# Rescheduled opening of the encoder block: the RMS sum of squares, the interleaving of weight-split units with the S5 parameter arithmetic on VectorE, and the S5 power tables

A Trainium2 kernel in raw Bass, reviewed for correctness before it was run.

## The reference

~~~python
import math
import jax, jax.numpy as jnp
from jax import lax
import numpy as np
D_MODEL = 2048
BATCH = 1
SEQ = 256
DEPTH = 1
N_META = 16
GRID_W = 64
ROW_WIN = 8
COL_WIN = 16
NA_HEAD_DIM = 64
NA_WIDTH = D_MODEL // 2
NA_HEADS = NA_WIDTH // NA_HEAD_DIM
SSM_WIDTH = D_MODEL // 2
SSM_GROUP = 16
SSM_GROUPS = SSM_WIDTH // SSM_GROUP
SSM_STATE = 64
DT_MIN = 1e-3
DT_MAX = 1e-1
D_FF = ((8 * D_MODEL // 3 + 255) // 256) * 256
CONV_W = 3
RMS_EPS = 1e-6
IN_SPLITS = [NA_WIDTH, 2 * NA_WIDTH, 3 * NA_WIDTH, 3 * NA_WIDTH + SSM_WIDTH,
             3 * NA_WIDTH + SSM_WIDTH + D_MODEL]
IN_COLS = 3 * NA_WIDTH + SSM_WIDTH + 2 * D_MODEL
kernel_name = "hybrid_natten_s5_convffn_encoder"
def rms_norm(x, g):
    xf = x.astype(jnp.float32)
    y = xf * lax.rsqrt(jnp.mean(xf * xf, axis=-1, keepdims=True) + RMS_EPS)
    return (y * g.astype(jnp.float32)).astype(x.dtype)
def neighbourhood_attention(q, k, v, rpb):
    b, L, h, dh = q.shape
    rows = (L - N_META) // GRID_W
    kr = min(ROW_WIN, rows)
    scale = dh ** -0.5
    qm, km, vm = q[:, :N_META], k[:, :N_META], v[:, :N_META]
    qg = q[:, N_META:].reshape(b, rows, GRID_W, h, dh)
    kg = k[:, N_META:].reshape(b, rows, GRID_W, h, dh)
    vg = v[:, N_META:].reshape(b, rows, GRID_W, h, dh)
    s_m = jnp.einsum('bqhd,bkhd->bhqk', qm, km).astype(jnp.float32) * scale
    p_m = jax.nn.softmax(s_m, axis=-1).astype(v.dtype)
    o_m = jnp.einsum('bhqk,bkhd->bqhd', p_m, vm)
    r_idx = jnp.arange(rows)
    row_start = jnp.clip(r_idx - kr // 2, 0, rows - kr)
    dr = row_start[:, None] + jnp.arange(kr)[None] - r_idx[:, None] + (ROW_WIN - 1)
    c_idx = jnp.arange(GRID_W)
    col_start = jnp.clip(c_idx - COL_WIN // 2, 0, GRID_W - COL_WIN)
    col_keys = col_start[:, None] + jnp.arange(COL_WIN)[None]
    dc = col_keys - c_idx[:, None] + (COL_WIN - 1)
    def row_block(args):
        q_r, r0, dr_r = args
        k_rows = lax.dynamic_slice_in_dim(kg, r0, kr, axis=1)
        v_rows = lax.dynamic_slice_in_dim(vg, r0, kr, axis=1)
        k_win = k_rows[:, :, col_keys]
        v_win = v_rows[:, :, col_keys]
        bias = rpb[:, dr_r[:, None, None], dc[None]]
        s_loc = (jnp.einsum('bchd,bicjhd->bhcij', q_r, k_win).astype(jnp.float32) * scale
                 + jnp.transpose(bias, (0, 2, 1, 3))[None].astype(jnp.float32))
        s_loc = s_loc.reshape(b, h, GRID_W, kr * COL_WIN)
        s_meta = jnp.einsum('bchd,bmhd->bhcm', q_r, km).astype(jnp.float32) * scale
        p = jax.nn.softmax(jnp.concatenate([s_loc, s_meta], axis=-1), axis=-1).astype(v.dtype)
        p_loc = p[..., :kr * COL_WIN].reshape(b, h, GRID_W, kr, COL_WIN)
        p_meta = p[..., kr * COL_WIN:]
        return (jnp.einsum('bhcij,bicjhd->bchd', p_loc, v_win)
                + jnp.einsum('bhcm,bmhd->bchd', p_meta, vm))
    o_g = lax.map(row_block, (jnp.moveaxis(qg, 1, 0), row_start, dr))
    o_g = jnp.moveaxis(o_g, 0, 1).reshape(b, rows * GRID_W, h, dh)
    return jnp.concatenate([o_m, o_g], axis=1)
def _ssm_combine(left, right):
    a_l, b_l = left
    a_r, b_r = right
    return a_r * a_l, a_r * b_l + b_r
def s5_direction(u, lam_re, lam_im, log_step, b_re, b_im, c_re, c_im, reverse):
    f32 = jnp.float32
    lam = lax.complex(lam_re.astype(f32), lam_im.astype(f32))
    step = jnp.exp(log_step.astype(f32))[:, None]
    lam_bar = jnp.exp(lam * step)
    b_mat = lax.complex(b_re.astype(f32), b_im.astype(f32))
    b_bar = ((lam_bar - 1.0) / lam)[..., None] * b_mat
    bu = jnp.einsum('blgc,gnc->blgn', u.astype(jnp.complex64), b_bar)
    a = jnp.broadcast_to(lam_bar, bu.shape)
    _, states = lax.associative_scan(_ssm_combine, (a, bu), axis=1, reverse=reverse)
    c_mat = lax.complex(c_re.astype(f32), c_im.astype(f32))
    return jnp.real(jnp.einsum('blgn,gcn->blgc', states, c_mat))
def s5_branch(u, lam_re, lam_im, log_step, b_re, b_im, c_re, c_im, d_skip, w_glu):
    b, L, _ = u.shape
    ug = u.astype(jnp.float32).reshape(b, L, SSM_GROUPS, SSM_GROUP)
    y = (s5_direction(ug, lam_re[0], lam_im[0], log_step[0], b_re[0], b_im[0], c_re[0], c_im[0], False)
         + s5_direction(ug, lam_re[1], lam_im[1], log_step[1], b_re[1], b_im[1], c_re[1], c_im[1], True)
         + ug * d_skip.astype(jnp.float32).reshape(SSM_GROUPS, SSM_GROUP))
    y = jax.nn.gelu(y.reshape(b, L, SSM_WIDTH).astype(u.dtype))
    return y * jax.nn.sigmoid(y @ w_glu)
def conv_gated_ffn(h, w_up, conv_w, conv_b, w_down):
    a, g = jnp.split(h @ w_up, 2, axis=-1)
    ap = jnp.pad(a, ((0, 0), (1, 1), (0, 0)))
    a = ap[:, :-2] * conv_w[0] + ap[:, 1:-1] * conv_w[1] + ap[:, 2:] * conv_w[2] + conv_b
    return (jax.nn.gelu(a) * g) @ w_down
def setup_inputs(seed: int = 0) -> dict:
    key = jax.random.key(seed)
    ks = jax.random.split(key, 24)
    f32 = jnp.float32
    G, N, C = SSM_GROUPS, SSM_STATE, SSM_GROUP
    def nrm(k, shape, scale):
        return jax.random.normal(k, shape, f32) * scale
    n_idx = jnp.arange(N, dtype=f32)
    lam_re = -0.5 + 0.01 * jax.random.normal(ks[5], (DEPTH, 2, G, N), f32)
    lam_im = math.pi * n_idx + 0.01 * jax.random.normal(ks[6], (DEPTH, 2, G, N), f32)
    log_step = jax.random.uniform(ks[7], (DEPTH, 2, G), f32, math.log(DT_MIN), math.log(DT_MAX))
    b_scale = (2.0 * C) ** -0.5
    c_scale = (2.0 * N) ** -0.5
    return {
        "x": nrm(ks[0], (BATCH, SEQ, D_MODEL), 1.0),
        "meta_tokens": nrm(ks[1], (N_META, D_MODEL), 1.0),
        "norm1_g": 1.0 + nrm(ks[2], (DEPTH, D_MODEL), 0.02),
        "w_in": nrm(ks[3], (DEPTH, D_MODEL, IN_COLS), D_MODEL ** -0.5),
        "na_rpb": nrm(ks[4], (DEPTH, NA_HEADS, 2 * ROW_WIN - 1, 2 * COL_WIN - 1), 0.02),
        "ssm_lam_re": lam_re,
        "ssm_lam_im": lam_im,
        "ssm_log_step": log_step,
        "ssm_b_re": nrm(ks[8], (DEPTH, 2, G, N, C), b_scale),
        "ssm_b_im": nrm(ks[9], (DEPTH, 2, G, N, C), b_scale),
        "ssm_c_re": nrm(ks[10], (DEPTH, 2, G, C, N), c_scale),
        "ssm_c_im": nrm(ks[11], (DEPTH, 2, G, C, N), c_scale),
        "ssm_d": nrm(ks[12], (DEPTH, SSM_WIDTH), 1.0),
        "w_glu": nrm(ks[13], (DEPTH, SSM_WIDTH, SSM_WIDTH), SSM_WIDTH ** -0.5),
        "w_proj_na": nrm(ks[14], (DEPTH, NA_WIDTH, D_MODEL), NA_WIDTH ** -0.5),
        "w_proj_ssm": nrm(ks[15], (DEPTH, SSM_WIDTH, D_MODEL), SSM_WIDTH ** -0.5),
        "w_out": nrm(ks[16], (DEPTH, D_MODEL, D_MODEL), D_MODEL ** -0.5),
        "norm2_g": 1.0 + nrm(ks[17], (DEPTH, D_MODEL), 0.02),
        "w_up": nrm(ks[18], (DEPTH, D_MODEL, 2 * D_FF), D_MODEL ** -0.5),
        "conv_w": nrm(ks[19], (DEPTH, CONV_W, D_FF), CONV_W ** -0.5),
        "conv_b": nrm(ks[20], (DEPTH, D_FF), 0.01),
        "w_down": nrm(ks[21], (DEPTH, D_FF, D_MODEL), D_FF ** -0.5),
        "final_g": 1.0 + nrm(ks[22], (D_MODEL,), 0.02),
    }
def reference(x, meta_tokens, norm1_g, w_in, na_rpb, ssm_lam_re, ssm_lam_im, ssm_log_step,
              ssm_b_re, ssm_b_im, ssm_c_re, ssm_c_im, ssm_d, w_glu, w_proj_na, w_proj_ssm,
              w_out, norm2_g, w_up, conv_w, conv_b, w_down, final_g):
    b = x.shape[0]
    meta = jnp.broadcast_to(meta_tokens.astype(x.dtype)[None], (b, N_META, D_MODEL))
    h = jnp.concatenate([meta, x], axis=1)
    L = h.shape[1]
    for l in range(DEPTH):
        hn = rms_norm(h, norm1_g[l])
        q, k, v, u, g_na, g_ssm = jnp.split(hn @ w_in[l], IN_SPLITS, axis=-1)
        q = q.reshape(b, L, NA_HEADS, NA_HEAD_DIM)
        k = k.reshape(b, L, NA_HEADS, NA_HEAD_DIM)
        v = v.reshape(b, L, NA_HEADS, NA_HEAD_DIM)
        y_na = neighbourhood_attention(q, k, v, na_rpb[l]).reshape(b, L, NA_WIDTH) @ w_proj_na[l]
        y_ssm = s5_branch(u, ssm_lam_re[l], ssm_lam_im[l], ssm_log_step[l], ssm_b_re[l],
                          ssm_b_im[l], ssm_c_re[l], ssm_c_im[l], ssm_d[l], w_glu[l]) @ w_proj_ssm[l]
        mixed = jax.nn.sigmoid(g_na) * y_na + jax.nn.sigmoid(g_ssm) * y_ssm
        h = h + mixed @ w_out[l]
        h = h + conv_gated_ffn(rms_norm(h, norm2_g[l]), w_up[l], conv_w[l], conv_b[l], w_down[l])
    h = rms_norm(h, final_g)
    return h[:, N_META:]
_drawn_inputs = setup_inputs
def setup_inputs(seed=0):
    import zlib
    import numpy as np
    out = dict(_drawn_inputs(seed))
    spreads = {}
    factors = {'norm1_g': 8.0,
     'na_rpb': 23.808,
     'ssm_lam_re': 64.0,
     'ssm_lam_im': 27.286,
     'ssm_log_step': 25.911,
     'ssm_b_re': 39.76,
     'ssm_b_im': 39.432,
     'ssm_c_re': 39.392,
     'ssm_c_im': 39.568,
     'norm2_g': 3.647,
     'conv_b': 23.946,
     'final_g': 7.971}
    for name, (base, spread) in spreads.items():
        noise = np.random.default_rng([zlib.crc32(name.encode()), seed]).standard_normal(out[name].shape)
        drawn = base * np.exp(spread * noise) if base else spread * noise
        out[name] = __import__('jax').numpy.asarray(drawn.astype(out[name].dtype))
    for name, factor in factors.items():
        out[name] = (out[name] * factor).astype(out[name].dtype)
    return out
~~~

## The kernel before

This version passed the check below.

Parts that the change does not touch are left out, as marked.

~~~python
import math
from contextlib import ExitStack
import numpy as np
import concourse.bass as bass
from concourse import mybir
D_MODEL = 2048
SEQ = 256
N_META = 16
GRID_W = 64
ROW_WIN = 8
COL_WIN = 16
DH = 64
HEADS = (D_MODEL // 2) // DH
HALF = D_MODEL // 2
GROUP = 16
GROUPS = HALF // GROUP
STATE = 64
D_FF = ((8 * D_MODEL // 3 + 255) // 256) * 256
EPS = 1e-6
SEED = 4
CONV_W = 3
DIRS = 2
P = 128
L = N_META + SEQ
LIVE = N_META - 2
NL = L - LIVE
KT = D_MODEL // P
KH = HALF // P
FT = D_FF // P
DEPTH = 4
UNIT = 1024
CB = 256
HB = 512
UKT = UNIT // CB
X_PARTS = ((0, 2), (2, 4), (4, 8), (8, 12), (12, 16))
G_SCAN = 6
G_SSM = 2
G_ATT = 2 * KT // 2 - G_SCAN - G_SSM
CHUNK = 4
NCH = L // CHUNK
PAIRS = GROUPS // 2
GSLOTS = 3
WSLOTS = 2
PB = P // (2 * GROUP)
TG = P // GROUP
LAGS = 2 * CHUNK - 1
GRID_ROWS = SEQ // GRID_W
SCALE = DH ** -0.5
MASKED = -1e30
RPB_COLS = 2 * COL_WIN - 1
QCOLS = GRID_W // 2
KCOLS = QCOLS + COL_WIN // 2
KSTEP = GRID_W - KCOLS
WK = N_META + GRID_ROWS * KCOLS
NB = WK - P
TWO_PI_HI = 6.28125
TWO_PI_MID = 0.0019350051879882812
TWO_PI_LO = 2 * math.pi - TWO_PI_HI - TWO_PI_MID
ROUND = 1.5 * 2 ** 23
PI_BELOW = 3.1415925
def encoder_block(nc, tokens, gain_cols, ssm_params, skip_cols, conv_cols, b_rows, c_rows, near_bias, w_in, w_glu,
                  w_proj_na, w_proj_ssm, w_out, w_up, w_down, final_g, out):
    F = mybir.dt.float32
    R = mybir.dt.float32r
    ACT = mybir.ActivationFunctionType
    ALU = mybir.AluOpType
    AX = mybir.AxisListType
    ds = bass.ds
    q_d = nc.dram_tensor("q_scratch", [KH, P, SEQ], F, kind="Internal").ap()
    k_d = nc.dram_tensor("k_scratch", [KH, P, 2 * WK], F, kind="Internal").ap()
    v_d = nc.dram_tensor("v_scratch", [2, WK, HALF], F, kind="Internal").ap()
    u_d = nc.dram_tensor("u_scratch", [KH, P, CHUNK, NCH], F, kind="Internal").ap()
    y_d = nc.dram_tensor("y_scratch", [KH, PB, 2, CHUNK, GROUP, NCH], F, kind="Internal").ap()
    ctx = ExitStack()
    with ctx:
        def sem(name):
            return ctx.enter_context(nc.semaphore(name))
# ... lines 78 to 110 left out
        X = at("scan_states", 0, [P, NCH + 1, DIRS * GROUPS])
# ... lines 112 to 138 left out
        WT = at("w_tr", 108032, [P, DIRS, PB, P])
# ... lines 140 to 155 left out
        S = at("scores", 80128, [P, 4, WK])
        bm = at("bias_reach", 83456, [P, 4, WK])
        PA = at("probs_t", 97664, [P, 4 * P])
# ... lines 159 to 179 left out
        ps = ctx.enter_context(nc.psum_tensor("ps", [P, 8, 512], F))
# ... lines 181 to 284 left out
        U_U, U_V, U_K, U_Q, U_G = 0, 16, 32, 48, 64
        U_GLU = U_G + 64
        U_PROJ = U_GLU + 8
        U_OUT = U_PROJ + 32
        U_UP = U_OUT + 32
        U_DOWN = U_UP + 4 * FT
        U_END = U_DOWN + 2 * FT
        ITERS_IN = 2
        GLU_BANKS = (4, 5, 0, 1, 2, 3, 6, 7)
        U_BANKS = (0, 2, 4, 2)
        def kblock(w, col, kq):
            return w[kq * UKT * P:(kq + 1) * UKT * P, ds(col, CB)].rearrange("(t p) c -> p t c", p=P)
        def slot(ring, k):
            return ring[:, k % DEPTH, :]
        def window(tile, h):
            return tile[:, :, WK * h + N_META:WK * (h + 1)].rearrange("p m (r c) -> p m r c", c=KCOLS)
        def window_of(tokens, h):
            return tokens.rearrange("p m (r c) -> p m r c", c=GRID_W)[:, :, :, KSTEP * h:KSTEP * h + KCOLS]
        def window_source(bank, h):
            return window_of(ps[:, bank:bank + 2, N_META:L], h)
        def window_meta(tile):
            return tile.rearrange("p m (h w) -> p m h w", h=2)[:, :, :, 0:N_META]
        def window_meta_source(bank):
# ... lines 308 to 323 left out
        def _(sp):
            def x_load(n):
                first, last = X_PARTS[n]
                sp.dma_start(x0T[:, first:last, :], tokens[:, first:last, :]).then_inc(s_x[n], 16)
            def load(base_u, k, src):
                if isinstance(base_u, int) and base_u + k < DEPTH:
                    pass
                else:
                    sp.wait_ge(s_lo, base_u + (k - DEPTH + 1))
                dst = slot(raw, k)
                if len(src.shape) == 3:
                    dst = dst.rearrange("p (t c) -> p t c", t=src.shape[1])
                sp.dma_start(dst, src).then_inc(s_raw[k % DEPTH], 16)
            def load_in(first, col0, i, units=range(8)):
                for k in units:
                    load(first + 8 * i, k, kblock(w_in[0], i * (2 * CB) + (col0 + (k // 4) * CB), k % 4))
# ... lines 340 to 353 left out
            first_load(7)
            sp.dma_start(prm[:, 0:3, :], ssm_params).then_inc(s_par, 16)
            sp.dma_start(dcol[:, :], skip_cols).then_inc(s_par, 16)
            sp.dma_start(cvw[:, :], conv_cols).then_inc(s_par, 16)
# ... lines 358 to 366 left out
            for k in range(8):
                load_in(U_U, 3 * HALF, 1, (k,))
                if k == 4:
                    sp.wait_ge(s_nl, KT + SEED)
                    sp.wait_ge(s_xsq, 4)
                if k >= 4:
                    table_load(0, k - 4)
# ... lines 374 to 447 left out
            sp.wait_ge(s_out, 64)
        def hi_unit(act, base_u, k):
            act.wait_ge(s_raw[k % DEPTH], base_u * 4 + 16 * (k // DEPTH + 1))
            if not (isinstance(base_u, int) and base_u + k < DEPTH):
                act.wait_ge(s_used, base_u + (k - DEPTH + 1))
            act.activation(slot(whi, k), slot(raw, k), ACT.Copy).then_inc(s_hi, 1)
        def lo_unit(pool, base_u, k):
            pool.wait_ge(s_hi, base_u + (k + 1))
            pool.tensor_tensor(slot(wlo, k), slot(raw, k), slot(whi, k).bitcast(F), ALU.subtract).then_inc(s_lo, 1)
        def split_loop(eng, unit, first, iters, per):
            with eng.Fori(0, iters) as i:
# ... lines 459 to 461 left out
        def _(pool):
# ... lines 463 to 514 left out
            for b in range(G_ATT):
                for n in range(4):
                    lo_unit(pool, U_G + DEPTH + 4 * (G_SCAN + G_SSM + b), n)
                    if n == 0 and b + 1 < G_ATT:
                        bias_reach(b + 1)
            for k in range(8):
# ... lines 521 to 526 left out
        def _(act):
            for seeded in (s_ge, s_vtd, s_vcp):
                act.sem_inc(seeded, SEED)
            act.dma_start(gains[:, :], gain_cols).then_inc(s_gain, 16)
            def norm_root(which, n):
                act.wait_ge(s_var, which + 1)
                act.activation(rstd[:, 0:n], rstd[:, 0:n], ACT.Sqrt).then_inc(s_sd, 1)
            def root_table():
                act.drain()
                act.activation(stat[:, 0, 0:1], ones[:, 0:1], ACT.Sqrt)
            act.wait_ge(s_const, 1)
            root_table()
            act.wait_ge(s_gain, 16)
            def x_hi(n):
                act.wait_ge(s_x[n], 16)
                for k in range(*X_PARTS[n]):
                    act.activation(hnh[:, k, :], x0T[:, k, :], ACT.Copy, scale=gains[:, k:k + 1]).then_inc(s_nh, 1)
            def x_square(q):
                if q >= 2:
                    act.wait_ge(s_xss, q - 1)
                act.activation(xsq[q % 2][:, :, :], x0T[:, 4 * q:4 * (q + 1), :], ACT.Square).then_inc(s_xsq, 1)
            hi_unit(act, U_U, 0)
            x_hi(0)
            x_hi(1)
            hi_unit(act, U_U, 1)
            for q in range(1, 4):
                x_hi(q + 1)
                hi_unit(act, U_U, 2 * q)
                hi_unit(act, U_U, 2 * q + 1)
            x_square(0)
            x_square(1)
            for q in range(2, 4):
                hi_unit(act, U_U, 6 + q)
                x_square(q)
            for k in range(10, 12):
                hi_unit(act, U_U, k)
            def u_store(n):
                act.wait_ge(s_u, n + 1)
                act.dma_start(u_d[2 * n:2 * n + 2, :, :, :].rearrange("k p j c -> p k (j c)"),
                              un[:, 2 * n:2 * n + 2, :, :].rearrange("p k j c -> p k (j c)")).then_inc(s_ust, 16)
            v = lambda n: prm[:, n, :]
            hi_unit(act, U_U, 12)
            norm_root(0, L)
            hi_unit(act, U_U, 13)
            u_store(0)
            act.wait_ge(s_par, 48)
            act.activation(v(3), v(2), ACT.Exp).then_inc(s_pa, 1)
            hi_unit(act, U_U, 14)
            u_store(1)
            act.wait_ge(s_pcp, 1)
            act.activation(v(6), v(4), ACT.Exp).then_inc(s_pa, 1)
            hi_unit(act, U_U, 15)
            act.wait_ge(s_pcp, 2)
            act.activation(v(8), v(7), ACT.Sin)
            act.activation(v(9), v(7), ACT.Sin, scale=0.5).then_inc(s_pa, 1)
            hi_unit(act, U_U, 16)
            u_store(2)
            for k in range(17, 20):
                hi_unit(act, U_U, k)
            u_store(3)
            act.wait_ge(s_tsp, 1)
# ... lines 588 to 654 left out
            def q_copy(n):
# ... lines 656 to 658 left out
                for m in range(2):
                    act.activation(stg[:, n % 2, m, 0:SEQ].rearrange("p (t r c) -> p t r c", t=2, c=QCOLS),
                                   by_query(ps[:, banks + m, 2:NL]), ACT.Copy)
                act.activation(qm[:, 2 * n:2 * n + 2, :], ps[:, banks:banks + 2, 0:2], ACT.Copy).then_inc(s_qev, 1)
                act.wait_ge(s_qev, n + 1)
                for m in range(2):
                    act.dma_start(q_d[2 * n + m, :, :], stg[:, n % 2, m, 0:SEQ]).then_inc(s_kst[n % 2], 16)
            def gate_copy(n):
                act.wait_ge(s_used, U_G + 4 * (n + 1))
                banks = 2 * ((n + 1) % 2)
                act.activation(gate_na[:, 2 * n:2 * n + 2, :], ps[:, banks:banks + 2, 0:NL], ACT.Copy).then_inc(s_ga, 1)
            for n in range(4):
                for k in range(4):
# ... lines 672 to 760 left out
            for i in range(4):
                for k in range(2):
# ... lines 763 to 765 left out
                    for m in range(2):
                        tile = 4 * i + (2 * k + m)
                        act.activation(hnh[:, ds(tile, 1), 0:NL].rearrange("p k n -> p (k n)"),
                                       xT[:, ds(tile, 1), LIVE:L].rearrange("p k n -> p (k n)"), ACT.Copy,
                                       scale=gains[:, ds(tile + KT, 1)]).then_inc(s_nh, 1)
                    for m in range(2):
                        tile = 4 * i + (2 * k + m)
                        if tile >= 2:
                            act.wait_ge(s_sqa, tile - 1)
                        act.activation(sq[:, m, 0:NL], xT[:, ds(tile, 1), LIVE:L].rearrange("p k n -> p (k n)"),
                                       ACT.Square).then_inc(s_sq, 1)
            root_table()
            def up_blocks(i, first):
# ... lines 779 to 807 left out
            def token_sum(t, h, c, nth):
                act.wait_ge(s_h2, nth)
                cols = slice(h * HALF + c * HB, h * HALF + (c + 1) * HB)
                act.activation(sqt[:, c, :], htok[:, t, cols], ACT.Square,
                               accum_out=fin[:, 0, 4 * t + 2 * h + c:4 * t + 2 * h + c + 1]).then_inc(s_sum, 1)
                act.drain()
# ... lines 814 to 827 left out
        def _(dve):
            for seeded in (s_nl, s_g, s_nm, s_al, s_mx, s_h1, s_fm, s_fl):
                dve.sem_inc(seeded, SEED)
            def lo(unit):
                lo_unit(dve, U_U, unit)
            def x_lo(k):
                dve.wait_ge(s_nh, k + 1)
                dve.scalar_tensor_tensor(out=hnl[:, k, :], in0=x0T[:, k, :], scalar=gains[:, k:k + 1],
                                         in1=hnh[:, k, :].bitcast(F), op0=ALU.mult, op1=ALU.subtract).then_inc(s_nl, 1)
            lo(0)
            for k in range(4):
                x_lo(k)
            lo(1)
            for q in range(1, 4):
                for k in range(4 * q, 4 * (q + 1)):
                    x_lo(k)
                lo(2 * q)
                lo(2 * q + 1)
            for q in range(4):
                dve.wait_ge(s_xsq, q + 1)
                tile = dve.reduce_sum(sq[:, min(q, 1), :], xsq[q % 2][:, :, :].rearrange("p k t -> p t k"), AX.X)
                if q:
                    dve.drain()
                    tile = dve.tensor_tensor(sq[:, 0, :], sq[:, 0, :], sq[:, 1, :], ALU.add)
                tile.then_inc(s_xss, 1)
                dve.drain()
                if q:
                    lo(7 + q)
            def gate_block(gate, f, two_banks):
                dve.tensor_tensor(gate[:, f:f + 2, :], two_banks,
                                  rstd[:, LIVE:L].unsqueeze(1).to_broadcast([P, 2, NL]), ALU.mult).then_inc(s_g, 1)
            def u_block(n):
                dve.wait_ge(s_used, U_U + max(4 * (n + 1), 7 + n))
                bank = U_BANKS[n]
                src = ps[:, bank:bank + 2, 0:L].rearrange("p k (c j) -> p k j c", j=CHUNK)
                by = rstd[:, :].rearrange("p (c j) -> p j c", j=CHUNK).unsqueeze(1).to_broadcast([P, 2, CHUNK, NCH])
                dve.tensor_tensor(un[:, 2 * n:2 * n + 2, :, :], src, by, ALU.mult).then_inc(s_u, 1)
            def k_block(n):
                dve.wait_ge(s_used, U_K + 4 * (n + 1))
                if n > 1:
                    dve.wait_ge(s_kst[n % 2], 32 * (n // 2))
# ... lines 869 to 875 left out
            def norm(which, n):
                dve.wait_ge(s_ss, which + 1)
                dve.tensor_scalar(rstd[:, 0:n], ps[:, 6, 0:n], 1.0 / D_MODEL, EPS, ALU.mult, ALU.add).then_inc(s_var, 1)
                dve.wait_ge(s_sd, which + 1)
                dve.reciprocal(rstd[:, 0:n], rstd[:, 0:n])
                dve.drain()
            v = lambda n: prm[:, n, :]
            def mul(o, a, b):
                dve.tensor_tensor(o, a, b, ALU.mult)
            def cmul(o, a, b, t):
                mul(t[0], a[0], b[0])
                mul(t[1], a[1], b[1])
                mul(t[2], a[0], b[1])
                mul(t[3], a[1], b[0])
                dve.drain()
                dve.tensor_tensor(o[0], t[0], t[1], ALU.subtract)
                dve.tensor_tensor(o[1], t[2], t[3], ALU.add)
                dve.drain()
            tmp = [v(n) for n in (11, 12, 13, 14)]
            a1 = (pw[:, 1, 0, :], pw[:, 1, 1, :])
            a2 = (pw[:, 2, 0, :], pw[:, 2, 1, :])
            for h in range(2):
                dve.memset(sgm[64 * h:64 * h + 64, 0:1], 2.0 * h - 1.0)
                dve.memset(sgm[64 * h:64 * h + 64, 1:2], 1.0 - 2.0 * h)
            norm(0, L)
            lo(11)
            u_block(0)
            dve.tensor_copy(prs[0:1, :].rearrange("p (h w) -> p h w", h=2)[:, :, 0:N_META],
                            rstd[0:1, 0:N_META].unsqueeze(1).to_broadcast([1, 2, N_META]))
            for h in range(2):
                dve.tensor_copy(window(prs[0:1, :].unsqueeze(1), h), window_of(rstd[0:1, N_META:L].unsqueeze(1), h))
            dve.tensor_copy(prq[0:1, 0:SEQ].rearrange("p (t r c) -> p t r c", t=2, c=QCOLS), by_query(rstd[0:1, N_META:L]))
            dve.tensor_copy(prq[0:1, SEQ:SEQ + 2], rstd[0:1, LIVE:N_META]).then_inc(s_rows, 1)
            u_block(1)
            dve.wait_ge(s_par, 48)
            lo(12)
            lo(13)
            dve.wait_ge(s_pa, 1)
            mul(v(4), v(0), v(3))
            mul(v(5), v(1), v(3))
            dve.drain()
            dve.tensor_scalar(v(10), v(5), 1.0 / (2 * math.pi), ROUND, ALU.mult, ALU.add).then_inc(s_pcp, 1)
            dve.drain()
            dve.tensor_scalar(v(10), v(10), ROUND, None, ALU.subtract)
            for c in (TWO_PI_HI, TWO_PI_MID, TWO_PI_LO):
                dve.drain()
                dve.scalar_tensor_tensor(out=v(5), in0=v(10), scalar=-c, in1=v(5), op0=ALU.mult, op1=ALU.add)
            dve.drain()
            dve.tensor_scalar(v(7), v(5), PI_BELOW, -PI_BELOW, ALU.min, ALU.max).then_inc(s_pcp, 1)
            u_block(2)
            lo(14)
            lo(15)
            dve.wait_ge(s_ptp, 1)
            dve.tensor_copy(tsp[:, 0:2], ps[:, 7, 0:2])
            dve.tensor_copy(tsp[0:NB, 2:4], ps[0:NB, 7, 2:4])
            dve.tensor_scalar(qsc[:, 0:2], ps[:, 7, 4:6], SCALE, None, ALU.mult)
            dve.tensor_scalar(qsc[0:2, 2:3], ps[0:2, 7, 6:7], SCALE, None, ALU.mult).then_inc(s_tsp, 1)
            lo(16)
            dve.wait_ge(s_pa, 3)
            mul(v(10), v(9), v(9))
            dve.drain()
            dve.tensor_scalar(v(10), v(10), -2.0, 1.0, ALU.mult, ALU.add)
            dve.drain()
            mul(a1[0], v(6), v(10))
            mul(a1[1], v(6), v(8))
            dve.drain()
            cmul(a2, a1, a1, tmp)
            lo(17)
            u_block(3)
            cmul((pw[:, 3, 0, :], pw[:, 3, 1, :]), a2, a1, tmp)
            cmul((pw[:, 4, 0, :], pw[:, 4, 1, :]), a2, a2, tmp)
            lo(18)
            dve.tensor_scalar(v(15), a1[0], 1.0, None, ALU.subtract)
            mul(v(16), v(0), v(0))
            mul(v(17), v(1), v(1))
            dve.drain()
            dve.tensor_tensor(v(16), v(16), v(17), ALU.add)
            mul(v(18), v(15), v(0))
            mul(v(19), a1[1], v(1))
            mul(v(20), a1[1], v(0))
            mul(v(21), v(15), v(1))
            dve.drain()
            dve.reciprocal(v(16), v(16))
            dve.tensor_tensor(v(18), v(18), v(19), ALU.add)
            dve.tensor_tensor(v(20), v(20), v(21), ALU.subtract)
            dve.drain()
            lo(19)
            mul(gq[:, 0, 0, :], v(18), v(16))
            mul(gq[:, 0, 1, :], v(20), v(16))
            dve.drain()
            three = [P, CHUNK - 1, P]
            q_re = gq[:, 0, 0, :].unsqueeze(1).to_broadcast(three)
            q_im = gq[:, 0, 1, :].unsqueeze(1).to_broadcast(three)
            cmul((gq[:, 1:CHUNK, 0, :], gq[:, 1:CHUNK, 1, :]), (pw[:, 1:CHUNK, 0, :], pw[:, 1:CHUNK, 1, :]), (q_re, q_im),
                 [prm[:, n:n + 3, :] for n in (0, 3, 6, 9)])
            lo(20)
            for d in range(DIRS):
                dq = slice(d * GROUPS, (d + 1) * GROUPS)
                kin = pw[:, 1:CHUNK + 1, :, dq] if d else pw[:, CHUNK:0:-1, :, dq]
                kout = gq[:, CHUNK - 1::-1, :, dq] if d else gq[:, :, :, dq]
                dve.tensor_copy(pwW1[:, dq, :], kin[:, :, 0, :].rearrange("p k q -> p q k"))
                dve.tensor_scalar(pwW2[:, dq, :], kin[:, :, 1, :].rearrange("p k q -> p q k"), sgm[:, 0:1], None, ALU.mult)
                dve.tensor_scalar(pwG1[:, dq, :], kout[:, :, 0, :].rearrange("p k q -> p q k"), sgm[:, 1:2], None, ALU.mult)
                dve.tensor_scalar(pwG2[:, dq, :], kout[:, :, 1, :].rearrange("p k q -> p q k"), -1.0, None, ALU.mult)
            lo(21)
            dve.tensor_copy(aa[:, 0, :], pw[:, CHUNK, 0, :])
            dve.tensor_scalar(aa[:, 1, :], pw[:, CHUNK, 1, :], sgm[:, 1:2], None, ALU.mult)
            dve.drain()
            dve.memset(X[:, 0, :], 0.0).then_inc(s_pd, 1)
            shape = [P, DIRS, TG, CHUNK, GROUP]
            def by_tile(table, t):
                return table[:, :, :].rearrange("p (d t e) c -> p d t e c", d=DIRS, t=KH)[:, :, t, :, :]
            def matrices(dst, pa, ta, pb, tb, t):
                o = dst.rearrange("p d e (j c) -> p d e j c", c=GROUP)
                u = t1[:, :, :, :].rearrange("p d e (j c) -> p d e j c", c=GROUP)
                for d in range(DIRS):
                    mul(o[:, d], by_tile(pa, t)[:, d].unsqueeze(3).to_broadcast(shape[:1] + shape[2:]),
                        by_tile(ta, t)[:, d].unsqueeze(2).to_broadcast(shape[:1] + shape[2:]))
                    mul(u[:, d], by_tile(pb, t)[:, d].unsqueeze(3).to_broadcast(shape[:1] + shape[2:]),
                        by_tile(tb, t)[:, d].unsqueeze(2).to_broadcast(shape[:1] + shape[2:]))
                dve.drain()
                return dve.tensor_tensor(dst, dst, t1[:, :, :, :], ALU.add)
            def w_make(t):
                if t >= WSLOTS:
                    dve.wait_ge(s_wtp, t - WSLOTS + 1)
                matrices(Wn[:, t % WSLOTS, :, :, :], pwW1, R1, pwW2, R2, t).then_inc(s_wm, 1)
                dve.drain()
            def g_make(t):
                if t >= GSLOTS:
                    dve.wait_ge(s_yps, t - GSLOTS + 1)
                matrices(Gn[:, t % GSLOTS, :, :, :], pwG1, C1, pwG2, C2, t).then_inc(s_gm, 1)
                dve.drain()
            for n in range(22, 32):
                lo(n)
            dve.wait_ge(s_tab[0], 96)
            w_make(0)
            lo(32)
            lo(33)
            w_make(1)
            lo(34)
            lo(35)
            def s_copy(t):
                dve.wait_ge(s_sps, t + 1)
                for g in range(2):
                    dst = X[:, 1:NCH + 1, GROUPS + TG * t + g:GROUPS + TG * (t + 1):2].rearrange("p c b -> p b c")
                    src = ps[:, 6 + g, 0:PB * NCH].rearrange("p (b c) -> p b c", b=PB)
                    last = dve.tensor_copy(dst, src[:, :, ::-1])
                last.then_inc(s_ssb, 1)
            for t in range(KH):
                lo(36 + 2 * t)
                if t == 0:
                    dve.wait_ge(s_vtp, 4 + SEED)
# ... lines 1028 to 1030 left out
                if t < KH - 1:
                    lo(37 + 2 * t)
                if t + WSLOTS < KH:
                    w_make(t + WSLOTS)
# ... lines 1035 to 1039 left out
            def scan_step(c):
                mul(prod[:, 0, :], X[:, c, :], step[:, 0, :])
                for h in range(2):
                    here, there = slice(64 * h, 64 * h + 64), slice(64 - 64 * h, 128 - 64 * h)
                    mul(prod[there, 1, :], X[here, c, :], step[here, 1, :])
                for r in range(2):
# ... lines 1046 to 1098 left out
            def att_scores(b):
# ... lines 1100 to 1108 left out
                dve.drain()
                dve.reduce_max(stat[:, 0, :], S[:, :, :], AX.X, negate=True).then_inc(s_nm, 1)
            def att_norm(b):
                dve.wait_ge(s_e, b + 1)
# ... lines 1113 to 1131 left out
            for b in range(G_ATT):
# ... lines 1133 to 1142 left out
                if b == 4:
                    dve.wait_ge(s_ygh, 1)
                    dve.tensor_tensor(ygl[:, :, :], yT[:, :, LIVE:L], ygh[:, :, :].bitcast(F), ALU.subtract).then_inc(s_ygl, 1)
                if b == G_ATT - 1:
                    att_pt(b)
# ... lines 1148 to 1153 left out
            dve.tensor_tensor(anl[:, :, 0:2], ps[:, 3, 0:2 * KH].rearrange("p (b t) -> p b t", t=2),
                              anh[:, :, 0:2].bitcast(F), ALU.subtract).then_inc(s_mal, 1)
            for n in range(KH):
                dve.wait_ge(s_sg, n + 1)
# ... lines 1158 to 1160 left out
                if n % 4 == 3:
                    for m in range(n - 3, n + 1):
                        dve.wait_ge(s_zh, m + 1)
                        dve.tensor_tensor(zl[:, m, :], mt[:, m % 4, :], zh[:, m, :].bitcast(F), ALU.subtract).then_inc(s_zl, 1)
            dve.wait_ge(s_gs, 2)
            dve.wait_ge(s_zl, KH)
            def mix_blocks(i, mixed_lo, first, done):
                for k in range(2):
# ... lines 1169 to 1176 left out
                    for m in range(2):
                        dve.tensor_tensor(mt[:, 2 * k + m, :], mt[:, 2 * k + m, :], gt[:, 2 * k + m, :], ALU.add).then_inc(s_mx, 1)
                    for m in range(2):
                        f = 4 * i + (2 * k + m)
                        dve.wait_ge(s_mh, f + 1)
                        dve.tensor_tensor(mixed_lo[:, ds(f - first, 1), :].rearrange("p k n -> p (k n)"), mt[:, 2 * k + m, :],
                                          mxh[:, ds(f, 1), :].rearrange("p k n -> p (k n)").bitcast(F),
                                          ALU.subtract).then_inc(s_ml, 1)
            mix_blocks(0, mxl[0], 0, (6, 8))
            mix_blocks(1, mxl[0], 0, (4, 8))
# ... lines 1187 to 1189 left out
            dve.wait_ge(s_xre, 16)
            def h1_lo(tile):
                dve.wait_ge(s_nh, tile + (KT + 1))
                dve.scalar_tensor_tensor(
                    out=hnl[:, ds(tile, 1), 0:NL].rearrange("p k n -> p (k n)"),
                    in0=xT[:, ds(tile, 1), LIVE:L].rearrange("p k n -> p (k n)"), scalar=gains[:, ds(tile + KT, 1)],
                    in1=hnh[:, ds(tile, 1), 0:NL].rearrange("p k n -> p (k n)").bitcast(F),
                    op0=ALU.mult, op1=ALU.subtract).then_inc(s_nl, 1)
            def square_add(tile):
                dve.wait_ge(s_sq, tile + 1)
                if tile == 0:
                    dve.tensor_copy(ps[:, 7, 0:NL], sq[:, 0, 0:NL]).then_inc(s_sqa, 1)
                else:
                    dve.tensor_tensor(sqj[:, 0:NL] if tile == KT - 1 else ps[:, 7, 0:NL], ps[:, 7, 0:NL],
                                      sq[:, tile % 2, 0:NL], ALU.add).then_inc(s_sqa, 1)
                dve.drain()
            for i in range(4):
# ... lines 1207 to 1218 left out
            with dve.Fori(0, FT // 4) as i:
                for k in range(2):
# ... lines 1221 to 1223 left out
                    for m in range(2):
# ... lines 1225 to 1230 left out
                        dve.scalar_tensor_tensor(out=cv[:, k, m, 0:SEQ - 1], in0=ps[:, 4 * k + m, 3:NL],
                                                 scalar=cvw[:, ds(f + 2 * FT, 1)], in1=cv[:, k, m, 0:SEQ - 1],
                                                 op0=ALU.mult, op1=ALU.add).then_inc(s_cd, 1)
                    dve.wait_ge(s_used, 16 * i + (U_UP + 8 * (k + 1)))
                    two = ps[:, 4 * k + 2:4 * k + 4, 0:SEQ]
# ... lines 1236 to 1241 left out
                    for m in range(2):
                        f = 4 * i + (2 * k + m)
                        dve.wait_ge(s_fh, f + 1)
                        dve.tensor_tensor(al[:, ds(f, 1), :].rearrange("p k n -> p (k n)"), ge[:, k, m, :],
                                          ah[:, ds(f, 1), :].rearrange("p k n -> p (k n)").bitcast(F),
                                          ALU.subtract).then_inc(s_fl, 1)
            def cols_of(h, c):
                return slice(h * HALF + c * HB, h * HALF + (c + 1) * HB)
# ... lines 1250 to 1255 left out
            def h2_add(t, h, c):
# ... lines 1257 to 1260 left out
                dve.tensor_tensor(htok[:, t, cols_of(h, c)], otok[:, t, cols_of(h, c)], ps[:, 4 * h + 2 * t + c, :],
                                  ALU.add).then_inc(s_h2, 1)
                dve.drain()
            def h2_gain(t, h, c):
# ... lines 1265 to 1272 left out
            for t in range(2):
# ... lines 1274 to 1276 left out
                dve.wait_ge(s_sum, 2 * t + 6)
                dve.reduce_sum(fin[:, 1, t:t + 1], fin[:, 0, 4 * t:4 * t + 4], AX.X)
                dve.drain()
                dve.tensor_scalar(fin[:, 1, 2 + t:3 + t], fin[:, 1, t:t + 1], 1.0 / D_MODEL, EPS, ALU.mult, ALU.add)\
                   .then_inc(s_var, 1)
                dve.wait_ge(s_sd, t + 3)
                dve.reciprocal(fin[:, 1, 6 + t:7 + t], fin[:, 1, 4 + t:5 + t]).then_inc(s_rs, 1)
                dve.drain()
                dve.tensor_scalar(otok[:, t, 0:HALF], otok[:, t, 0:HALF], fin[:, 1, 6 + t:7 + t], None, ALU.mult)\
                   .then_inc(s_oc[0], 1)
        @block.tensor
        def _(pe):
            for seeded in (s_pv, s_vtp):
                pe.sem_inc(seeded, SEED)
            mm = nc.tensor.matmul
            def half_unit(base_u, k, q, units, m, xh, xl, lo, n, bank, by_tile=False):
                if m == 0:
                    pe.wait_ge(s_lo, base_u + (k + 1))
                for t in range(UKT):
                    kt = q * UKT + t
                    cols = slice(t * CB + m * P, t * CB + (m + 1) * P)
                    o = ps[:, bank, 0:n]
                    if by_tile:
                        pe.wait_ge(s_nl, kt + 1 + SEED)
                    low = xl[kt // KH][:, kt % KH, lo:lo + n] if isinstance(xl, tuple) else xl[:, kt, lo:lo + n]
                    mm(o, slot(whi, k)[:, cols], xh[:, kt, lo:lo + n], start=kt == 0, stop=False)
                    mm(o, slot(whi, k)[:, cols], low, start=False, stop=False)
                    ins = mm(o, slot(wlo, k)[:, cols], xh[:, kt, lo:lo + n], start=False, stop=kt == units * UKT - 1)
                if m == 1:
                    ins.then_inc(s_used, 1)
            def product(base_u, k0, units, xh, xl, lo, n, banks, split_before=None, split=s_nl, between=None):
                for q in range(units):
                    if split_before is not None:
                        pe.wait_ge(split, split_before + UKT * (q + 1))
                    for m in range(2):
                        half_unit(base_u, k0 + q, q, units, m, xh, xl, lo, n, banks[m])
                    if between and q == 1:
                        between()
            def idle_passes(n):
                for _ in range(n):
                    mm(ps[:, 3, 0:P], ones[:, :], ones[:, :], start=True, stop=True)
            pe.wait_ge(s_const, 1)
            idle_passes(14)
            for k in range(8):
                q, blk = k // 2, k % 2
                if q:
                    pe.wait_ge(s_nl, UKT * (q + 1) + SEED)
                for m in range(2):
                    half_unit(U_U, k, q, 4, m, hnh, hnl, 0, L, U_BANKS[blk] + m, by_tile=k == 0)
            def scale_sum():
                pe.wait_ge(s_xss, 4)
                mm(ps[:, 6, 0:L], ones[:, :], sq[:, 0, :], start=True, stop=True).then_inc(s_ss, 1)
            def scale_transposes():
                pe.wait_ge(s_rows, 1)
                pe.wait_ge(s_const, 2)
                for h in range(2):
                    nc.tensor.transpose(ps[:, 7, h:h + 1], prs[0:1, WK * h:WK * h + P], ident[0:1, 0:1])
                    nc.tensor.transpose(ps[0:NB, 7, 2 + h:3 + h], prs[0:1, WK * h + P:WK * (h + 1)], ident[0:1, 0:1])
                for t in range(2):
                    nc.tensor.transpose(ps[:, 7, 4 + t:5 + t], prq[0:1, P * t:P * (t + 1)], ident[0:1, 0:1])
                nc.tensor.transpose(ps[0:2, 7, 6:7], prq[0:1, SEQ:SEQ + 2], ident[0:1, 0:1]).then_inc(s_ptp, 1)
            product(U_U, 8, 4, hnh, hnl, 0, L, (4, 5), between=scale_sum)
            pe.wait_ge(s_u, 2)
            product(U_U, 12, 4, hnh, hnl, 0, L, (2, 3), between=scale_transposes)
            def v_transposes(i, k):
                pe.wait_ge(s_vtd, 2 * i + (k + 1 + SEED))
                pe.wait_ge(s_vcp, 2 * i + (k - 1 + SEED))
                pe.wait_ge(s_tsp, 1)
                pe.wait_ge(s_u, 3)
                b = 4 + 2 * (k % 2)
                for m in range(2):
                    for t in range(2):
                        nc.tensor.transpose(ps[:, b, t * CB + m * P:t * CB + (m + 1) * P],
                                            stg[:, k % 2, m, WK * t:WK * t + P], ident[:, :])
                        ins = nc.tensor.transpose(ps[0:NB, b + 1, t * CB + m * P:t * CB + (m + 1) * P],
                                                  stg[:, k % 2, m, WK * t + P:WK * (t + 1)], ident[:, :])
                ins.then_inc(s_vtp, 1)
            def v_blocks(i, start):
                for k in range(2):
                    if start and k:
                        pe.wait_ge(s_u, 4)
                    pe.wait_ge(s_vtd, 2 * i + (k - 1 + SEED))
                    product(U_V + 8 * i, 4 * k, 4, hnh, hnl, 0, L, (2 * k, 2 * k + 1))
                    if k or not start:
                        v_transposes(i, k - 1)
            v_blocks(0, True)
            with pe.Fori(1, ITERS_IN) as i:
                v_blocks(i, False)
            def dense(u, xlo, n, banks):
                for m in range(2):
                    half_unit(U_U, u, u % 4, 4, m, hnh, hnl, xlo, n, banks + m)
            def w_trans(t):
                pe.wait_ge(s_wm, t + 1)
# ... lines 1370 to 1491 left out
            def values(b):
                j = b % 2
                pe.wait_ge(s_ptsb, b + 1)
                pe.wait_ge(s_sr, min(b + 2, G_ATT))
                for t in range(2):
                    for part in range(2):
# ... lines 1498 to 1620 left out
_WEIGHTS = ["w_in", "w_glu", "w_proj_na", "w_proj_ssm", "w_out", "w_up", "w_down", "final_g"]
# ... lines 1622 to 1656 left out
def kernel(**inputs):
# ... lines 1658 to 1663 left out
    for name, a in layouts(inputs).items():
        arrays[f"in_{name}"] = a
        args.append(nc.dram_tensor(f"in_{name}", a.shape, _mybir.dt.from_np(a.dtype), kind="ExternalInput").ap())
    args.append(nc.dram_tensor("out_h", (1, SEQ, D_MODEL), _mybir.dt.float32, kind="ExternalOutput").ap())
# ... lines 1668 to 1671 left out
~~~

## The change

The change shortens the start of the block, where VectorE limits progress. The sum of squares becomes elementwise adds into one running buffer, with two folds at the end in place of four strided reductions. The scale sum and scale transposes are issued one unit earlier on TensorE. The `lo` weight splits are spread through the S5 parameter arithmetic so that TensorE is fed sooner, and the power tables for the chunked scan are built in the same loop.

~~~diff
--- before.py
+++ after.py
@@ -543,9 +543,9 @@
                     act.activation(hnh[:, k, :], x0T[:, k, :], ACT.Copy, scale=gains[:, k:k + 1]).then_inc(s_nh, 1)
             def x_square(q):
                 if q >= 2:
                     act.wait_ge(s_xss, q - 1)
-                act.activation(xsq[q % 2][:, :, :], x0T[:, 4 * q:4 * (q + 1), :], ACT.Square).then_inc(s_xsq, 1)
+                act.activation(xsq[q == 1][:, :, :], x0T[:, 4 * q:4 * (q + 1), :], ACT.Square).then_inc(s_xsq, 1)
             hi_unit(act, U_U, 0)
             x_hi(0)
             x_hi(1)
             hi_unit(act, U_U, 1)
@@ -564,10 +564,10 @@
                 act.wait_ge(s_u, n + 1)
                 act.dma_start(u_d[2 * n:2 * n + 2, :, :, :].rearrange("k p j c -> p k (j c)"),
                               un[:, 2 * n:2 * n + 2, :, :].rearrange("p k j c -> p k (j c)")).then_inc(s_ust, 16)
             v = lambda n: prm[:, n, :]
+            norm_root(0, L)
             hi_unit(act, U_U, 12)
-            norm_root(0, L)
             hi_unit(act, U_U, 13)
             u_store(0)
             act.wait_ge(s_par, 48)
             act.activation(v(3), v(2), ACT.Exp).then_inc(s_pa, 1)
@@ -842,18 +842,20 @@
                 for k in range(4 * q, 4 * (q + 1)):
                     x_lo(k)
                 lo(2 * q)
                 lo(2 * q + 1)
-            for q in range(4):
+            total = xsq[1]
+            for q in range(1, 4):
                 dve.wait_ge(s_xsq, q + 1)
-                tile = dve.reduce_sum(sq[:, min(q, 1), :], xsq[q % 2][:, :, :].rearrange("p k t -> p t k"), AX.X)
-                if q:
-                    dve.drain()
-                    tile = dve.tensor_tensor(sq[:, 0, :], sq[:, 0, :], sq[:, 1, :], ALU.add)
-                tile.then_inc(s_xss, 1)
+                dve.tensor_tensor(total[:, :, :], total[:, :, :], xsq[0][:, :, :], ALU.add).then_inc(s_xss, 1)
                 dve.drain()
-                if q:
+                if q < 3:
                     lo(7 + q)
+            dve.tensor_tensor(sq[:, :, :], total[:, 0:2, :], total[:, 2:4, :], ALU.add)
+            dve.drain()
+            dve.tensor_tensor(sq[:, 0, :], sq[:, 0, :], sq[:, 1, :], ALU.add).then_inc(s_xss, 1)
+            lo(10)
+            lo(11)
             def gate_block(gate, f, two_banks):
                 dve.tensor_tensor(gate[:, f:f + 2, :], two_banks,
                                   rstd[:, LIVE:L].unsqueeze(1).to_broadcast([P, 2, NL]), ALU.mult).then_inc(s_g, 1)
             def u_block(n):
@@ -897,20 +899,20 @@
             for h in range(2):
                 dve.memset(sgm[64 * h:64 * h + 64, 0:1], 2.0 * h - 1.0)
                 dve.memset(sgm[64 * h:64 * h + 64, 1:2], 1.0 - 2.0 * h)
             norm(0, L)
-            lo(11)
+            lo(12)
             u_block(0)
             dve.tensor_copy(prs[0:1, :].rearrange("p (h w) -> p h w", h=2)[:, :, 0:N_META],
                             rstd[0:1, 0:N_META].unsqueeze(1).to_broadcast([1, 2, N_META]))
             for h in range(2):
                 dve.tensor_copy(window(prs[0:1, :].unsqueeze(1), h), window_of(rstd[0:1, N_META:L].unsqueeze(1), h))
             dve.tensor_copy(prq[0:1, 0:SEQ].rearrange("p (t r c) -> p t r c", t=2, c=QCOLS), by_query(rstd[0:1, N_META:L]))
             dve.tensor_copy(prq[0:1, SEQ:SEQ + 2], rstd[0:1, LIVE:N_META]).then_inc(s_rows, 1)
             u_block(1)
+            lo(13)
+            lo(14)
             dve.wait_ge(s_par, 48)
-            lo(12)
-            lo(13)
             dve.wait_ge(s_pa, 1)
             mul(v(4), v(0), v(3))
             mul(v(5), v(1), v(3))
             dve.drain()
@@ -922,9 +924,8 @@
                 dve.scalar_tensor_tensor(out=v(5), in0=v(10), scalar=-c, in1=v(5), op0=ALU.mult, op1=ALU.add)
             dve.drain()
             dve.tensor_scalar(v(7), v(5), PI_BELOW, -PI_BELOW, ALU.min, ALU.max).then_inc(s_pcp, 1)
             u_block(2)
-            lo(14)
             lo(15)
             dve.wait_ge(s_ptp, 1)
             dve.tensor_copy(tsp[:, 0:2], ps[:, 7, 0:2])
             dve.tensor_copy(tsp[0:NB, 2:4], ps[0:NB, 7, 2:4])
@@ -940,12 +941,13 @@
             mul(a1[1], v(6), v(8))
             dve.drain()
             cmul(a2, a1, a1, tmp)
             lo(17)
+            cmul((pw[:, 3, 0, :], pw[:, 3, 1, :]), a2, a1, tmp)
             u_block(3)
-            cmul((pw[:, 3, 0, :], pw[:, 3, 1, :]), a2, a1, tmp)
+            lo(18)
             cmul((pw[:, 4, 0, :], pw[:, 4, 1, :]), a2, a2, tmp)
-            lo(18)
+            lo(19)
             dve.tensor_scalar(v(15), a1[0], 1.0, None, ALU.subtract)
             mul(v(16), v(0), v(0))
             mul(v(17), v(1), v(1))
             dve.drain()
@@ -953,32 +955,41 @@
             mul(v(18), v(15), v(0))
             mul(v(19), a1[1], v(1))
             mul(v(20), a1[1], v(0))
             mul(v(21), v(15), v(1))
+            lo(20)
             dve.drain()
             dve.reciprocal(v(16), v(16))
             dve.tensor_tensor(v(18), v(18), v(19), ALU.add)
             dve.tensor_tensor(v(20), v(20), v(21), ALU.subtract)
             dve.drain()
-            lo(19)
             mul(gq[:, 0, 0, :], v(18), v(16))
             mul(gq[:, 0, 1, :], v(20), v(16))
+            lo(21)
             dve.drain()
             three = [P, CHUNK - 1, P]
             q_re = gq[:, 0, 0, :].unsqueeze(1).to_broadcast(three)
             q_im = gq[:, 0, 1, :].unsqueeze(1).to_broadcast(three)
-            cmul((gq[:, 1:CHUNK, 0, :], gq[:, 1:CHUNK, 1, :]), (pw[:, 1:CHUNK, 0, :], pw[:, 1:CHUNK, 1, :]), (q_re, q_im),
-                 [prm[:, n:n + 3, :] for n in (0, 3, 6, 9)])
-            lo(20)
+            w_re, w_im = pw[:, 1:CHUNK, 0, :], pw[:, 1:CHUNK, 1, :]
+            parts = [prm[:, n:n + 3, :] for n in (0, 3, 6, 9)]
+            mul(parts[0], w_re, q_re)
+            mul(parts[1], w_im, q_im)
+            lo(22)
+            mul(parts[2], w_re, q_im)
+            mul(parts[3], w_im, q_re)
+            dve.drain()
+            dve.tensor_tensor(gq[:, 1:CHUNK, 0, :], parts[0], parts[1], ALU.subtract)
+            dve.tensor_tensor(gq[:, 1:CHUNK, 1, :], parts[2], parts[3], ALU.add)
+            dve.drain()
             for d in range(DIRS):
-                dq = slice(d * GROUPS, (d + 1) * GROUPS)
-                kin = pw[:, 1:CHUNK + 1, :, dq] if d else pw[:, CHUNK:0:-1, :, dq]
+                lo(23 + d)
+                dq = slice(GROUPS * d, GROUPS * (d + 1))
+                kin = pw[:, 0:CHUNK, :, dq] if d else pw[:, CHUNK - 1::-1, :, dq]
                 kout = gq[:, CHUNK - 1::-1, :, dq] if d else gq[:, :, :, dq]
                 dve.tensor_copy(pwW1[:, dq, :], kin[:, :, 0, :].rearrange("p k q -> p q k"))
                 dve.tensor_scalar(pwW2[:, dq, :], kin[:, :, 1, :].rearrange("p k q -> p q k"), sgm[:, 0:1], None, ALU.mult)
                 dve.tensor_scalar(pwG1[:, dq, :], kout[:, :, 0, :].rearrange("p k q -> p q k"), sgm[:, 1:2], None, ALU.mult)
                 dve.tensor_scalar(pwG2[:, dq, :], kout[:, :, 1, :].rearrange("p k q -> p q k"), -1.0, None, ALU.mult)
-            lo(21)
             dve.tensor_copy(aa[:, 0, :], pw[:, CHUNK, 0, :])
             dve.tensor_scalar(aa[:, 1, :], pw[:, CHUNK, 1, :], sgm[:, 1:2], None, ALU.mult)
             dve.drain()
             dve.memset(X[:, 0, :], 0.0).then_inc(s_pd, 1)
@@ -1004,9 +1015,9 @@
                 if t >= GSLOTS:
                     dve.wait_ge(s_yps, t - GSLOTS + 1)
                 matrices(Gn[:, t % GSLOTS, :, :, :], pwG1, C1, pwG2, C2, t).then_inc(s_gm, 1)
                 dve.drain()
-            for n in range(22, 32):
+            for n in range(25, 32):
                 lo(n)
             dve.wait_ge(s_tab[0], 96)
             w_make(0)
             lo(32)
@@ -1303,15 +1314,15 @@
                     mm(o, slot(whi, k)[:, cols], low, start=False, stop=False)
                     ins = mm(o, slot(wlo, k)[:, cols], xh[:, kt, lo:lo + n], start=False, stop=kt == units * UKT - 1)
                 if m == 1:
                     ins.then_inc(s_used, 1)
-            def product(base_u, k0, units, xh, xl, lo, n, banks, split_before=None, split=s_nl, between=None):
+            def product(base_u, k0, units, xh, xl, lo, n, banks, split_before=None, split=s_nl, between=None, between_unit=1):
                 for q in range(units):
                     if split_before is not None:
                         pe.wait_ge(split, split_before + UKT * (q + 1))
                     for m in range(2):
                         half_unit(base_u, k0 + q, q, units, m, xh, xl, lo, n, banks[m])
-                    if between and q == 1:
+                    if between and q == between_unit:
                         between()
             def idle_passes(n):
                 for _ in range(n):
                     mm(ps[:, 3, 0:P], ones[:, :], ones[:, :], start=True, stop=True)
@@ -1334,11 +1345,11 @@
                     nc.tensor.transpose(ps[0:NB, 7, 2 + h:3 + h], prs[0:1, WK * h + P:WK * (h + 1)], ident[0:1, 0:1])
                 for t in range(2):
                     nc.tensor.transpose(ps[:, 7, 4 + t:5 + t], prq[0:1, P * t:P * (t + 1)], ident[0:1, 0:1])
                 nc.tensor.transpose(ps[0:2, 7, 6:7], prq[0:1, SEQ:SEQ + 2], ident[0:1, 0:1]).then_inc(s_ptp, 1)
-            product(U_U, 8, 4, hnh, hnl, 0, L, (4, 5), between=scale_sum)
+            product(U_U, 8, 4, hnh, hnl, 0, L, (4, 5), between=scale_sum, between_unit=0)
             pe.wait_ge(s_u, 2)
-            product(U_U, 12, 4, hnh, hnl, 0, L, (2, 3), between=scale_transposes)
+            product(U_U, 12, 4, hnh, hnl, 0, L, (2, 3), between=scale_transposes, between_unit=0)
             def v_transposes(i, k):
                 pe.wait_ge(s_vtd, 2 * i + (k + 1 + SEED))
                 pe.wait_ge(s_vcp, 2 * i + (k - 1 + SEED))
                 pe.wait_ge(s_tsp, 1)
~~~

## The check

The check is the build for the chip, then a run in the instruction-level simulator with its race detector on. The run must end, and the outputs must be finite and agree with the reference within bounds. The ways it can end:

A. it passes
B. a data race: two accesses to the same memory (SBUF, PSUM or DRAM) that nothing orders, a PSUM bank conflict among them
C. a semaphore race: a wait that different increments can meet, or an increment or clear that is not ordered with a wait and can change what the wait sees
D. deadlock or hang: instructions wait on each other for ever, whether the build finds the cycle, the simulator stops, or the run times out
E. NaN or inf turns up in an output or on the way
F. wrong values: finite, but they differ from the reference by more than the check allows
G. a read of memory that was never written or still holds another tile's data, or an access out of bounds
H. the build refuses the kernel: no space, an operand or instruction that the hardware rules do not allow, or a check of the builder such as low-precision accumulation
I. the chip stops the program with an error

## The review, before the run

**Sum of squares.** ACT writes squares 0, 2 and 3 into `xsq[0]` and square 1 into `xsq[1]`.
- DVE first adds after `s_xsq` reaches 2. ACT rewrites `xsq[0]` for q=2 only after `s_xss` reaches 1, and for q=3 only after 2. Each increment sits on the add that read the buffer.
- The loop gives `s_xss` three increments and the last fold gives the fourth. `pe.wait_ge(s_xss, 4)` therefore still means that `sq[:, 0, :]` is complete.
- Drains separate the dependent adds. Summation order changes only rounding. Safe.

**`lo` order and count.** The new sequence is 8, 9, 10, 11, 12, 13, 14, 15, 16, 17, 18, 19, 20, 21, 22, 23, 24, then 25 to 31. No unit is missing or repeated.

**Deadlock.**
- `scale_sum` follows unit 8 and needs `s_xss`=4, which needs only hi/lo units up to 9.
- ACT now runs `norm_root` before `hi_unit` 12. DVE's `norm` comes after `lo(11)`, whose hi unit ACT issues earlier. No cycle.
- `scale_transposes` follows unit 12. It needs `s_rows`, which DVE sets after `lo(12)` and `u_block(0)`; hi 12 needs `s_used`≥9.
- `lo(14)` now precedes the `s_pa` wait. ACT reaches hi 14 after `s_par` and its own Exp, with no DVE step still pending.
- `u_block(3)` needs `s_used`≥16, so `lo(15)`, which is earlier.
- `lo(20)` to `lo(24)` need PE uses 17 to 21. The visible code shows nothing in that chain waiting for `s_pd`; the hidden ACT lines leave a small risk.

**PSUM.** Bank 6 is written by `scale_sum` and read by `norm`. Bank 7 is written by the transposes and read after `s_ptp`. Banks 2 and 3 are reused after `s_u`≥2, then again after 4. These orders are unchanged.

**Split `cmul` for `gq`.** The four products go to disjoint `prm` slices, followed by a drain, the combines and another drain. The `lo` units in between touch only ring slots. Safe.

**Least trusted: `kin`.** It was `pw[:, 1:CHUNK + 1]` and `pw[:, CHUNK:0:-1]`, powers 1..4. It is now `pw[:, 0:CHUNK]` and `pw[:, CHUNK - 1::-1]`, powers 0..3. Two things follow.

First, the algebra no longer closes. `gq` still holds powers 0..3, so the carry must already contain one extra factor of lambda. Token j of a chunk needs lambda^(j+1) times the previous end state. The old W (4,3,2,1) with G (0,1,2,3) gives that; the new W (3,2,1,0) loses one factor.

With these inputs the lost factor is invisible. `log_step` is scaled by 25.911, so it lies in about [-179, -59.7] and the step is at most about 1e-26. Then lambda_bar is 1 to fp32 precision and q is about 1e-26 or zero. The scan adds nothing measurable beside `u * d`, so a merely wrong finite power would not trip the comparison.

Second, `pw[:, 0]` is now read. The visible writes are `a1` = `pw[:, 1]`, `a2` = `pw[:, 2]`, and the `cmul`s into `pw[:, 3]` and `pw[:, 4]`. The visible DVE parameter code never writes row 0. The old code had no need of it: `gq[:, 0]` is formed directly from `v(18)`, `v(20)` and `v(16)`, and every old slice starts at 1 or stops before 0.

Unless a hidden Pool memset fills row 0, or it overlays bytes written earlier, the simulator supplies NaN there. The NaN enters one of the four columns of `pwW1` and `pwW2` per direction, then `Wn`, the chunk states `X` and y. The tiny q does not help, since NaN times zero is NaN. The GLU and projections then spread it to every output.

If a hidden Pool memset fills row 0 with a moderate finite value, the kernel likely passes despite the wrong algebra. That is the main alternative.

Chances: A 0.24, B 0.03, C 0.01, D 0.04, E 0.46, F 0.07, G 0.13, H 0.01, I 0.01.

Forecast: E

## The result

The version read memory that it had not written, or went out of bounds.

~~~text
RuntimeError: Attempt to read data for sbuf tensor powers_69 (id: 26) accessed memory that's partially uninitialized
~~~

## The repair

A later version passed the same check. Against the failing version:

~~~diff
--- before.py
+++ after.py
@@ -977,19 +977,19 @@
             mul(parts[2], w_re, q_im)
             mul(parts[3], w_im, q_re)
             dve.drain()
             dve.tensor_tensor(gq[:, 1:CHUNK, 0, :], parts[0], parts[1], ALU.subtract)
             dve.tensor_tensor(gq[:, 1:CHUNK, 1, :], parts[2], parts[3], ALU.add)
             dve.drain()
             for d in range(DIRS):
                 lo(23 + d)
                 dq = slice(GROUPS * d, GROUPS * (d + 1))
-                kin = pw[:, 0:CHUNK, :, dq] if d else pw[:, CHUNK - 1::-1, :, dq]
+                kin = pw[:, 1:CHUNK + 1, :, dq] if d else pw[:, CHUNK:0:-1, :, dq]
                 kout = gq[:, CHUNK - 1::-1, :, dq] if d else gq[:, :, :, dq]
                 dve.tensor_copy(pwW1[:, dq, :], kin[:, :, 0, :].rearrange("p k q -> p q k"))
                 dve.tensor_scalar(pwW2[:, dq, :], kin[:, :, 1, :].rearrange("p k q -> p q k"), sgm[:, 0:1], None, ALU.mult)
                 dve.tensor_scalar(pwG1[:, dq, :], kout[:, :, 0, :].rearrange("p k q -> p q k"), sgm[:, 1:2], None, ALU.mult)
                 dve.tensor_scalar(pwG2[:, dq, :], kout[:, :, 1, :].rearrange("p k q -> p q k"), -1.0, None, ALU.mult)
             dve.tensor_copy(aa[:, 0, :], pw[:, CHUNK, 0, :])
             dve.tensor_scalar(aa[:, 1, :], pw[:, CHUNK, 1, :], sgm[:, 1:2], None, ALU.mult)
             dve.drain()
             dve.memset(X[:, 0, :], 0.0).then_inc(s_pd, 1)
~~~

## Why

**The fault.** The line that causes it is this one:

`kin = pw[:, 0:CHUNK, :, dq] if d else pw[:, CHUNK - 1::-1, :, dq]`

`CHUNK` is 4. Before the change the slices were `pw[:, 1:CHUNK + 1, :, dq]` and `pw[:, CHUNK:0:-1, :, dq]`. They read rows 1 to 4 and 4 down to 1, because a stop of 0 excludes row 0. After the change they read rows 0 to 3 and 3 down to 0, because an open stop includes row 0.

**What is written in `pw`.** The printed code fills four rows. `mul(a1[0], v(6), v(10))` and `mul(a1[1], v(6), v(8))` fill row 1. `cmul(a2, a1, a1, tmp)` fills row 2, and the two later `cmul` calls fill `pw[:, 3]` and `pw[:, 4]`. No printed line writes row 0.

No printed line needed row 0 before. The zeroth entry of the other table, `gq[:, 0]`, comes directly from `v(18)`, `v(20)` and `v(16)`. The slices `w_re` and `w_im` start at row 1.

**How the message comes about.** In the trip d = 0, after `lo(23)`, VectorE runs `dve.tensor_copy(pwW1[:, dq, :], kin[:, :, 0, :].rearrange("p k q -> p q k"))`. That read covers rows 3, 2, 1 and 0 of the real plane. Three rows are written and one is not, so the access is "partially uninitialized".

The message names the tensor `powers_69` and no instruction. This copy is the first printed line in program order that touches row 0. The declaration of `pw` is among the lines left out. The name and the repair together identify it as that tensor.

**A second defect in the same line.** The carry needs powers that add up. An input at position i of one chunk reaches the output at position j of the next with power 4 - i + j. For the forward direction `pwG1` and `pwG2` take `gq` rows 0 to 3, which supply power j. `pwW1` and `pwW2` must therefore supply 4 - i, that is 4, 3, 2, 1. The failing line supplies 3, 2, 1, 0 and loses one factor of the transition.

**The repair.** Its single changed line restores the slices of the version before. It removes the read of row 0 and also restores the missing factor, so it is a cure. Filling row 0 with ones and zeros instead would have answered the tool and left the powers one short (not run).

The rest of the change stays in the passing version: the new sum of squares, the moved `lo` units, the split `cmul` and the earlier PE calls. None of it caused this failure.

**What is not settled.** No run shows whether the lost factor alone would fail the comparison. With `log_step` scaled by 25.911 the step is at most about 1e-26, so the transition is 1 to fp32 precision and the scan adds almost nothing. The comparison would then probably not see it (not run).

## On a chip

By the code, yes: the reads through `kin` would take whatever bytes lie in row 0 of `pw` and carry them into one of the four chunk positions of `pwW1` and, scaled by `sgm`, of `pwW2` in each direction, and the other three positions would hold a power one too low whatever those bytes were. How far the outputs would move depends on the leftover bytes and on the inputs; nothing shown measures it.

## The review in hindsight

The review named the cause and chose another letter. It marked `kin` as the least trusted place, listed the rows that are written, and found that `pw[:, 0]` has no visible writer. That listing was the deciding step, and its account of the lost factor is right too.

It went wrong at "the simulator supplies NaN there. The NaN enters one of the four columns of `pwW1` and `pwW2`". There it assumed that the read goes through and that the first failure shows further on, in `Wn`, `X` or the outputs. The question was what fails first. The first event in program order is the `tensor_copy` that reads rows 3 to 0 with row 0 unwritten, and that event is case G in itself. Its own finding, a read with no writer, already described G, yet G received 0.13 against 0.46 for E.

The condition it kept open, a hidden fill of row 0, was fair, since parts of the kernel are left out.

## What to carry to other kernels

When a change shifts the bounds of a slice over a table, list the rows that are written beside the rows that the new slice reads. A slice of step -1 with stop 0 ends at row 1, while one with an open stop includes row 0. Check as well that the tables multiplied together still add up to the right powers, because filling the missing row would hide the read and keep the wrong product. In the simulator this read with no writer failed at the read itself, before its value reached any output; nothing shown says that a chip would stop there.
